# A change to a kernel

A Trainium2 kernel in Tile. Each change is traced through the code before it is run; then its result is given, and at the end why.

## The inputs

From the reference program:

~~~python
D_MODEL = 1024
BATCH = 1
SEQ = 512
DEPTH = 2
CHUNK = 64
EPS = 1e-6
ROPE_THETA = 10000.0
N_BRANCH = 3
GM_GROUPS = 4
GM_GROUP_DIM = 128
GM_WIDTH = GM_GROUPS * GM_GROUP_DIM
GM_BLOCK = 128
ATT_HEADS = 4
ATT_HEAD_DIM = 128
ATT_WIDTH = ATT_HEADS * ATT_HEAD_DIM
IDX_HEADS = 8
IDX_DIM = 64
TOPK_MAX = 256
Q_BLOCK = 128
LRU_BLOCKS = 8
LRU_BLOCK_DIM = 64
LRU_WIDTH = LRU_BLOCKS * LRU_BLOCK_DIM
LRU_CONV = 4
LRU_C = 8.0
FFN_DIM = 2816
FFN_CONV = 3
IN_SIZES = (GM_WIDTH, GM_WIDTH, ATT_WIDTH, ATT_WIDTH, ATT_WIDTH,
            IDX_HEADS * IDX_DIM, IDX_DIM, IDX_HEADS, LRU_WIDTH, LRU_WIDTH)
IN_SPLITS = tuple(int(v) for v in np.cumsum(IN_SIZES)[:-1])
D_IN = int(sum(IN_SIZES))
BRANCH_WIDTH = 512
kernel_name = 'hybrid_gmlp_dsa_rglru_convffn_block'
_first_inputs = setup_inputs
_narrow_inputs = setup_inputs
~~~

The reference program's inputs, by name, type and shape:

~~~text
x: float32 [1, 512, 1024]
c: float32 [1, 1024]
w_mod: float32 [2, 1024, 6144]
b_mod: float32 [2, 6144]
g_pre1: float32 [2, 1024]
g_post1: float32 [2, 1024]
w_in: float32 [2, 1024, 4168]
gm_v_g: float32 [2, 512]
gm_w_s: float32 [2, 4, 128, 128]
gm_b_s: float32 [2, 4, 128]
lru_conv_w: float32 [2, 4, 512]
lru_conv_b: float32 [2, 512]
lru_w_r: float32 [2, 8, 64, 64]
lru_b_r: float32 [2, 512]
lru_w_i: float32 [2, 8, 64, 64]
lru_b_i: float32 [2, 512]
lru_lam: float32 [2, 512]
w_branch: float32 [2, 3, 512, 1024]
w_gate: float32 [2, 1024, 3072]
b_gate: float32 [2, 3072]
w_o: float32 [2, 1024, 1024]
g_pre2: float32 [2, 1024]
g_post2: float32 [2, 1024]
ffn_w_up: float32 [2, 1024, 5632]
ffn_conv_w: float32 [2, 3, 5632]
ffn_conv_b: float32 [2, 5632]
ffn_w_down: float32 [2, 2816, 1024]
~~~

## The kernel

This version passes the check below. Parts that the changes do not touch are left out, as marked.

~~~python
from contextlib import ExitStack
import numpy as np
import concourse.bass as bass
import concourse.tile as tile
from concourse import mybir
from concourse._compat import with_exitstack
F32 = mybir.dt.float32
F32R = mybir.dt.float32r
I32 = mybir.dt.int32
AF = mybir.ActivationFunctionType
ALU = mybir.AluOpType
AX = mybir.AxisListType
P = 128
D = 1024
KT = D // P
SEQ = 512
TB = SEQ // P
DEPTH = 2
FFN = 2816
FT = FFN // P
EPS = 1e-6
NEG = -1.0e30
TOPK = 128
C_Q, C_K, C_V, C_QI, C_KI, C_WI, C_LX, C_LG = 1024, 1536, 2048, 2560, 3072, 3136, 3144, 3656
O_CW, O_CB, O_BR, O_BI, O_LAM, O_GV, O_BG, O_FW, O_FB, O_WI, O_SH = (
    0, 16, 20, 24, 28, 32, 36, 60, 192, 236, 300)
NCOL = 316
# ... lines 28 to 35 stand in the diff
        for p in range(4):
            r += [("gate", b, 2 * p), ("gate", b, 2 * p + 1), ("br", b, p)]
        return r
    n += branch(2)
    n += [("v", t) for t in range(4)]
    for j in range(4):
        n += [("k", j), ("q", j)]
    n += branch(0) + branch(1)
    n += [("wo", k) for k in range(KT)]
    for j in range(FT):
        n += [("up", j), ("up", FT + j)]
    n += [("dn", k) for k in range(FT)]
    return n
UNITS = unit_names()
NU = len(UNITS)
@with_exitstack
def trunk_kernel(ctx: ExitStack, tc: tile.TileContext, x, cc, wm, wu, cp, rows, gmw, gmb, lruw, cst, out):
    nc = tc.nc
# ... lines 54 to 61 stand in the diff
    pp = ctx.enter_context(tc.tile_pool(name="pp", bufs=8, space=bass.MemoryType.PSUM))
    dp = ctx.enter_context(tc.tile_pool(name="dp", bufs=1, space=bass.MemoryType.DRAM))
    ctx.enter_context(tc.manual_schedule())
    V, A_, G_, T_ = nc.vector, nc.scalar, nc.gpsimd, nc.tensor
    cnt = [0]
    def nm(s):
        cnt[0] += 1
        return f"{s}_{cnt[0]}"
    def S(dt=F32, shape=None):
        return sp.tile(shape or [P, 512], dt, tag="S", name=nm("s"), bufs=NS)
    def small(w=8, dt=F32):
        return sp.tile([P, w], dt, tag="sm", name=nm("sm"), bufs=40)
    def bank(shape=None):
        return pp.tile(shape or [P, 512], F32, tag="ps", name=nm("ps"))
    def act(o, i, f, bias=0.0, scale=1.0, acc=None):
        if acc is None:
            A_.activation(o, i, f, bias=bias, scale=scale)
        else:
            A_.activation(o, i, f, bias=bias, scale=scale, accum_out=acc)
    def copy(o, i, scale=1.0):
        A_.activation(o, i, AF.Copy, scale=scale)
    def tt(o, a, b, op, eng=None):
        (eng or V).tensor_tensor(o, a, b, op)
    def ts(o, a, s1, s2, op0, op1=None, eng=None):
        if op1 is None:
            (eng or V).tensor_scalar(o, a, s1, None, op0=op0)
        else:
            (eng or V).tensor_scalar(o, a, s1, s2, op0=op0, op1=op1)
    def stt(o, a, s, b, op0, op1):
        V.scalar_tensor_tensor(o, a, s, b, op0=op0, op1=op1)
# ... lines 92 to 101 stand in the diff
            self.nd = 0
            self.ncv = 0
            self.hold = None
            self.st = {}
# ... lines 106 to 112 stand in the diff
                self.nd += 1
        def conv(self, upto):
            lim = (self.cur if self.hold is None else self.hold) + RB
            while self.ncv < min(upto, lim, DEPTH * NU):
                self.dma(self.ncv + 1)
                t = self.st.pop(self.ncv)
                h = wp.tile([P, 1024], F32R, tag="wh", name=nm("wh"), bufs=RB)
# ... lines 120 to 126 stand in the diff
            assert UNITS[self.cur % NU][0] == kind, (UNITS[self.cur % NU], kind)
            self.conv(self.cur + 1 + LA)
            w = self.w.pop(self.cur)
            self.cur += 1
            return w
    W = Stream()
    class Bg:
# ... lines 134 to 141 stand in the diff
                while budget > 0 and t[1] <= self.slot:
                    try:
                        c = next(t[0])
                    except StopIteration:
                        self.tasks.remove(t)
                        break
                    if c < 0:
                        t[1] = self.slot - c
                    else:
                        budget -= c
        def drain(self):
            for t in self.tasks:
                for _ in t[0]:
                    pass
            self.tasks = []
        def finish(self, gen):
            for t in list(self.tasks):
                if t[0] is gen:
                    for _ in gen:
# ... lines 161 to 184 stand in the diff
    cos_i, sin_i = ks[:, K_CI:K_CI + 512], ks[:, K_SI:K_SI + 512]
    craw = one.tile([P, KT], F32, name="craw")
# ... lines 187 to 192 stand in the diff
    G_.memset(bias0, 0.0)
    G_.memset(bias0[0:64, 64:128], NEG)
    xd = dp.tile([TB, P, D], F32, name="xd")
    mod = {}
# ... lines 197 to 238 stand in the diff
        hT[0] = one.tile([P, KT, 512], F32R, tag="hh", name=nm("hh"))
        hT[1] = one.tile([P, KT, 512], F32R, tag="hl", name=nm("hl"))
    def sumsq(srcs):
        s = small(2)
# ... lines 243 to 254 stand in the diff
            sl = slice(hf * 512, (hf + 1) * 512)
            stt(t, xs[hf], y, mod["A", s][:, sl], M, M)
            tt(t, t, mod["B", s][:, sl], AD, G_)
            xa.append(t)
        return xa
    def norm_out(tb, xa):
        for hf in range(2):
            p = bank([P, 4, P])
            for i in range(4):
                T_.transpose(p[:, i, :], xa[hf][:, i * P:(i + 1) * P], ident)
            oh = hT[0][:, hf * 4:hf * 4 + 4, tb * P:(tb + 1) * P]
# ... lines 266 to 277 stand in the diff
        for _ in range(n):
            w = W.get(kind)
            p = bank()
            cm(p, w, 0, 256)
            us.append((w, p))
        return us
    def finish_halves(us):
        for w, p in us:
            cm(p, w, 256, 256)
            carry.append(p)
    def col(kind, budget=2.0):
        if carry:
            p = carry.pop(0)
            return p
        p = bank()
        w = W.get(kind)
        cm(p, w)
        return p
# ... lines 296 to 356 stand in the diff
        copy(r[64:128], p[0:64])
        d = S()
        tt(d, p, cs, M)
        tt(r, r, sn, M, G_)
        tt(d, d, r, AD, G_)
        return d
    def indexer(qi, kih, wi, res):
        for i in (3, 2, 1):
            n = P * (i + 1)
            acc = S()
            for h in range(8):
                p = bank()
                mm(p[:, :n], qi[h // 2][:, i * P:(i + 1) * P], kih[h % 2][:, :n], True, True)
                if h == 0:
                    r = acc
# ... lines 372 to 387 left out
            cur = sc
            for it in range(TOPK // 8):
                m = m8[:, it * 8:it * 8 + 8]
                V.max(m, cur[:, :n])
                if it < TOPK // 8 - 1:
                    V.match_replace(wk[:, :n], m, cur[:, :n], -3.0e38)
                cur = wk
                yield 1.2 * n / 512
            t = m8[:, TOPK - 1:TOPK]
            need = small(1)
            V.tensor_scalar(junk2[:, :TOPK], m8, t, None, op0=ALU.is_equal, op1=AD, accum_out=need)
            eq = S()
            gt = S()
            ts(eq[:, :n], sc[:, :n], t, None, ALU.is_equal)
            ts(gt[:, :n], sc[:, :n], t, 1.0, ALU.is_gt, SU)
            V.tensor_tensor_scan(wk[:, :n], eq[:, :n], eq[:, :n], 0.0, AD, ALU.max)
            yield 1.4
            stt(wk[:, :n], wk[:, :n], need, eq[:, :n], ALU.is_le, M)
            tt(gt[:, :n], gt[:, :n], wk[:, :n], AD)
            b = S()
# ... lines 408 to 415 stand in the diff
                mm(p, wts[wi_][:, t * P:(t + 1) * P], xc[t], True, True)
                o = S()
                act(o, p, AF.Sigmoid, bias=lw[:, ob + t:ob + t + 1])
                lst.append(o)
            yield 0.1
        sp8, sp4 = softplus(lw)
        aa = []
        for t in range(4):
            tt(ii[t], ii[t], xc[t], M, G_)
            a = S()
            act(a, rr[t], AF.Exp, scale=sp8[:, t:t + 1])
            act(rr[t], rr[t], AF.Tanh, scale=sp4[:, t:t + 1])
            aa.append(a)
            yield 0.5
        for t in range(4):
            V.tensor_scalar(rr[t], rr[t], 1e-34, None, op0=ALU.max)
            act(rr[t], rr[t], AF.Sqrt)
            yield 0.5
        for t in range(4):
            stt(rr[t], aa[t], 1.0, rr[t], AD, M)
# ... lines 436 to 442 stand in the diff
        na = small(4)
        V.tensor_scalar(na, lam, -1.0, None, op0=M)
        tt(na, na, lam, ALU.min)
        e = small(4)
        act(e, na, AF.Exp)
        z = small(4)
        V.tensor_scalar(z, e, 2.0, None, op0=AD)
        V.reciprocal(z, z)
        tt(z, z, e, M)
        z2 = small(4)
        tt(z2, z, z, M)
        s = small(4)
        V.memset(s, 2.0 / 17)
        for k in (15, 13, 11, 9, 7, 5, 3, 1):
            tt(s, s, z2, M)
            V.tensor_scalar(s, s, 2.0 / k, None, op0=AD)
        tt(s, s, z, M)
        m = small(4)
        V.tensor_scalar(m, lam, -1.0, 0.0, op0=M, op1=ALU.max)
        tt(s, s, m, AD)
        s8, s4 = small(4), small(4)
        V.tensor_scalar(s8, s, -8.0, None, op0=M)
        V.tensor_scalar(s4, s, 4.0, None, op0=M)
        return s8, s4
    def ln_tok(g):
        st = small(6)
        V.bn_stats(st, g)
# ... lines 470 to 479 stand in the diff
                mm(p[:, n, :], vh[n][:, g * P:(g + 1) * P], ws[:, g * P:(g + 1) * P], True, True)
            t = S(shape=[P, 4, P])
            bb = bs[:, g * P:(g + 1) * P][:, None, :].to_broadcast([P, 4, P])
            stt(t, p, lw[:, O_GV + g:O_GV + g + 1], bb, M, AD)
            t2 = t.rearrange("p a b -> p (a b)")
            tt(t2, t2, u[g], M, G_)
            yh, yl = S(F32R), S(F32R)
# ... lines 487 to 496 stand in the diff
            mx = small(1)
            V.tensor_tensor_reduce(s[:, :n], p[:, :n], bias[i][:, :n], P ** -0.5, -3.0e38, AD, ALU.max, mx)
            nmx = small(1)
            V.tensor_scalar(nmx, mx, -1.0, None, op0=M)
            sm = small(1)
            act(s[:, :n], s[:, :n], AF.Exp, bias=nmx, acc=sm)
# ... lines 503 to 566 stand in the diff
        xc = []
        for t in range(4):
            p = col("lx")
            o = S()
            c = lambda tap: lw[:, O_CW + tap * 4 + t:O_CW + tap * 4 + t + 1]
            act(o, p, AF.Identity, bias=lw[:, O_CB + t:O_CB + t + 1], scale=c(3))
            for d in (1, 2, 3):
# ... lines 574 to 583 stand in the diff
            act(o, p, AF.Gelu_apprx_tanh)
            gl.append(o)
            B.pump(3.0)
        ws, bs = S(), S()
        nc.sync.dma_start(ws, gmw[l])
        V.memset(ws[64:128].rearrange("p (g t) -> p g t", g=4)[:, :, 0:64], 0.0)
        srcb = gmb[l]
        nc.sync.dma_start(bs, bass.AP(tensor=srcb.tensor, offset=srcb.offset, ap=[[0, P], [1, 512]]))
# ... lines 592 to 603 stand in the diff
        vh = []
        for p in tok_units("gv"):
# ... lines 606 to 633 stand in the diff
            for pr in range(4):
                th = []
                for j in (2 * pr, 2 * pr + 1):
                    p = col("gate")
                    t = S()
                    act(t, p, AF.Tanh, bias=bg2[:, b * 8 + j:b * 8 + j + 1], scale=0.5)
                    th.append(t)
# ... lines 641 to 653 stand in the diff
                    else:
                        stt(th[i], th[i], 1.0, p, AD, M)
                        tt(m[j], m[j], th[i], AD, None if last else G_)
                    if last:
                        a, c = S(F32R), S(F32R)
                        copy(a, m[j], 0.5)
                        stt(c, m[j], 0.5, a.bitcast(F32), M, SU)
# ... lines 661 to 667 stand in the diff
            o = S()
            copy(o, p)
# ... lines 670 to 683 stand in the diff
            B.drain()
            return yb
        branch(1, get_yb, False, True, 2.5)
        B.drain()
        xs = []
        for tb in range(TB):
            xs.append([S(), S()])
# ... lines 691 to 703 stand in the diff
            c = lambda tap: lw[:, O_FW + tap * 44 + j:O_FW + tap * 44 + j + 1]
            act(o, p, AF.Identity, bias=lw[:, O_FB + j:O_FB + j + 1], scale=c(2))
            for d in (1, 2):
                stt(o[:, d:], p[:, :512 - d], c(2 - d), o[:, d:], M, AD)
            return o
        for j in range(FT):
            zg = conv3(col("up"), j)
            act(zg, zg, AF.Silu)
            B.pump(1.3)
            zv = conv3(col("up"), FT + j)
            tt(zg, zg, zv, M, G_)
            aj.append(zg)
            B.pump(1.3)
        B.drain()
        def act_split(k):
            yh, yl = S(F32R), S(F32R)
            split(yh, yl, aj[k])
            aj[k] = None
            return yh, yl
        pre = {}
        def hl_of(k):
            for kk in range(k, min(k + 2, FT)):
# ... lines 726 to 753 stand in the diff
    w_o, up, dn = a["w_o"], a["ffn_w_up"], a["ffn_w_down"]
    wu = np.zeros((DEPTH, NU, P, 1024), f)
    def tile_of(w):
        return w.reshape(KT, P, P).transpose(1, 0, 2).reshape(P, 1024)
    def pair_of(w):
        return w.reshape(2, P, 512).transpose(1, 0, 2).reshape(P, 1024)
    for l in range(DEPTH):
        wi = w_in[l]
        for i, u in enumerate(UNITS):
            k, j = u[0], u[1]
            if k in ("lx", "lg", "gu", "q", "k"):
                c0 = {"lx": C_LX, "lg": C_LG, "gu": 0, "q": C_Q, "k": C_K}[k] + j * P
                wu[l, i] = tile_of(wi[:, c0:c0 + P])
            elif k == "qi":
                w = wi[:, C_QI + j * P:C_QI + (j + 1) * P].reshape(D, 2, 2, 32).transpose(0, 2, 1, 3)
# ... lines 769 to 773 left out
            elif k in ("gv", "v"):
                c0 = 512 if k == "gv" else C_V
                wu[l, i] = pair_of(wi[j * 256:(j + 1) * 256, c0:c0 + 512])
            elif k == "gate":
                c0 = j * D + u[2] * P
# ... lines 779 to 784 left out
            elif k == "up":
                wu[l, i] = tile_of(up[l][:, j * P:(j + 1) * P])
            elif k == "dn":
                wu[l, i] = dn[l][j * P:(j + 1) * P]
    cp = np.zeros((DEPTH, P, NCOL), f)
    def cols(v):
        return v.reshape(-1, P).T
    for l in range(DEPTH):
        c = cp[l]
        c[:, O_CW:O_CW + 16] = cols(a["lru_conv_w"][l])
        c[:, O_CB:O_CB + 4] = cols(a["lru_conv_b"][l])
        c[:, O_BR:O_BR + 4] = cols(a["lru_b_r"][l])
        c[:, O_BI:O_BI + 4] = cols(a["lru_b_i"][l])
        c[:, O_LAM:O_LAM + 4] = cols(a["lru_lam"][l])
        c[:, O_GV:O_GV + 4] = cols(a["gm_v_g"][l])
        c[:, O_BG:O_BG + 24] = cols(a["b_gate"][l])
# ... lines 801 to 806 stand in the diff
        for i, n in enumerate(("g_pre1", "g_post1", "g_pre2", "g_post2")):
            rows[l * 10 + 6 + i] = a[n][l]
    gmw = a["gm_w_s"].transpose(0, 3, 1, 2).reshape(DEPTH, P, 512)
    gmb = a["gm_b_s"].reshape(DEPTH, 512)
    lruw = np.zeros((DEPTH, 2, P, 4, P), f)
    for i, n in enumerate(("lru_w_r", "lru_w_i")):
        w = a[n].reshape(DEPTH, 4, 2, 64, 64)
        for e in range(2):
            lruw[:, i, e * 64:(e + 1) * 64, :, e * 64:(e + 1) * 64] = w[:, :, e].transpose(0, 2, 1, 3)
    lruw = lruw.reshape(DEPTH, 2, P, 512)
    k = np.zeros((P, NCST), f)
# ... lines 818 to 822 left out
    for oc, os_, dim, idx in ((K_CA, K_SA, 128, p % 64), (K_CI, K_SI, 64, p % 32)):
# ... lines 824 to 835 left out
def kernel(**inputs):
# ... lines 837 to 841 left out
    for n in _INS:
        a = np.ascontiguousarray(laid[n])
        arrays[f"in_{n}_dram"] = a
        args.append(nc.dram_tensor(f"in_{n}_dram", a.shape, mybir.dt.from_np(a.dtype), kind="ExternalInput").ap())
    args.append(nc.dram_tensor("out_0_dram", (TB, P, D), F32, kind="ExternalOutput").ap())
# ... lines 847 to 850 left out
~~~

## The check

Each version is built for the chip and then run in the instruction-level simulator with its race detector on. The run must end, and the outputs must be finite and agree with the reference within bounds. A version can fail by a data race, a semaphore race, a deadlock, NaN or inf, wrong values, a read of memory that it has not written, or a refusal by the build. The simulator fills memory that was never written with NaN and refuses most reads of bytes that still belong to an earlier tile. Tile gives a tile its slot at its first write; tiles of one tag take their slots in the order in which the code first writes them, while other ready work may be reordered; a deadlock over slots is found when the kernel is built.

## Change 1, to the kernel above

~~~diff
--- before.py
+++ after.py
@@ -28,8 +28,9 @@
 K_ID, K_ONE, K_M, K_CA, K_SA, K_CI, K_SI = 0, 128, 256, 258, 770, 1282, 1794
 NCST = 2306
 def unit_names():
-    n = [("qi", j) for j in range(4)] + [("ki", 0)]
-    n += [("lx", j) for j in range(4)] + [("lg", j) for j in range(4)]
+    n = [("lx", j) for j in range(4)]
+    n += [("qi", j) for j in range(4)] + [("ki", 0)]
+    n += [("lg", j) for j in range(4)]
     n += [("gv", t) for t in range(4)] + [("gu", j) for j in range(4)]
     def branch(b):
         r = []
@@ -54,8 +55,9 @@
     RB = 5
     LA = 3
     NS = 39
-    TAIL = 3
-    NHALF = 2
+    NST = 6
+    TAIL = 4
+    NHALF = 3
     one = ctx.enter_context(tc.tile_pool(name="one", bufs=1))
     wp = ctx.enter_context(tc.tile_pool(name="wp", bufs=1))
     sp = ctx.enter_context(tc.tile_pool(name="sp", bufs=1))
@@ -92,10 +94,19 @@
     M, AD, SU = ALU.mult, ALU.add, ALU.subtract
     def mm(o, l, r, start, stop):
         T_.matmul(o, l, r, start=start, stop=stop)
-    def mm3(o, lh, ll, rh, rl, start, stop):
+    def mm3(o, l, r, start, stop):
+        (lh, ll), (rh, rl) = l, r
         T_.matmul(o, lh, rh, start=start, stop=False)
         T_.matmul(o, ll, rh, start=False, stop=False)
         T_.matmul(o, lh, rl, start=False, stop=stop)
+    class Weight:
+        def __init__(self, hi, lo):
+            self.hi, self.lo = hi, lo
+        def __call__(self, c0, n):
+            if len(self.hi) == 1:
+                return self.hi[0][:, c0:c0 + n], self.lo[0][:, c0:c0 + n]
+            i, c = divmod(c0, 512)
+            return self.hi[i][:, c:c + n], self.lo[i][:, c:c + n]
     class Stream:
         def __init__(self):
             self.cur = 0
@@ -106,7 +117,7 @@
             self.w = {}
         def dma(self, upto):
             while self.nd < min(upto, DEPTH * NU):
-                t = wp.tile([P, 1024], F32, tag="wst", name=nm("wst"), bufs=4)
+                t = wp.tile([P, 1024], F32, tag="wst", name=nm("wst"), bufs=NST)
                 l, u = divmod(self.nd, NU)
                 nc.sync.dma_start(t, wu[l, u])
                 self.st[self.nd] = t
@@ -120,7 +131,22 @@
                 lo = wp.tile([P, 1024], F32R, tag="wl", name=nm("wl"), bufs=RB)
                 copy(h, t)
                 tt(lo, t, h.bitcast(F32), SU)
-                self.w[self.ncv] = (h, lo)
+                self.w[self.ncv] = Weight([h], [lo])
+                self.ncv += 1
+                self.dma(self.ncv + 4)
+        def extra(self, n):
+            for _ in range(n):
+                self.dma(self.ncv + 1)
+                t = self.st.pop(self.ncv)
+                hs, ls = [], []
+                for i in range(2):
+                    h, lo = S(F32R), S(F32R)
+                    sl = slice(i * 512, (i + 1) * 512)
+                    copy(h, t[:, sl])
+                    tt(lo, t[:, sl], h.bitcast(F32), SU, G_)
+                    hs.append(h)
+                    ls.append(lo)
+                self.w[self.ncv] = Weight(hs, ls)
                 self.ncv += 1
                 self.dma(self.ncv + 4)
         def get(self, kind):
@@ -134,8 +160,8 @@
         def __init__(self):
             self.tasks = []
             self.slot = 0
-        def add(self, gen):
-            self.tasks.append([gen, 0])
+        def add(self, gen, first=False):
+            self.tasks.insert(0 if first else len(self.tasks), [gen, 0])
         def pump(self, budget):
             self.slot += 1
             for t in list(self.tasks):
@@ -161,24 +187,12 @@
                         pass
                     self.tasks.remove(t)
     B = Bg()
-    def rsqrt(h, n=1):
-        i = small(n, I32)
-        V.tensor_scalar(i, h.bitcast(I32), 1, None, op0=ALU.arith_shift_right)
-        y = small(n)
-        V.tensor_scalar(y.bitcast(I32), i, -1.0, float(0x5F375A86 - 0x00400000 - (1 << 31)), op0=M, op1=AD)
-        for _ in range(3):
-            t = small(n)
-            if n == 1:
-                stt(t, y, h, y, M, M)
-            else:
-                tt(t, y, h, M)
-                tt(t, t, y, M)
-            y2 = small(n)
-            stt(y2, t, 1.5, y, SU, M)
-            y = y2
+    def rsqrt(h):
+        y = small(1)
+        G_.tensor_tensor(y, h, mhalf, ALU.pow)
         return y
     ks = one.tile([P, NCST], F32, name="ks")
-    nc.sync.dma_start(ks, cst)
+    nc.sync.dma_start(ks[:, :K_CA], cst[:, :K_CA])
     ident = ks[:, K_ID:K_ID + P]
     ones = ks[:, K_ONE:K_ONE + P]
     cos_a, sin_a = ks[:, K_CA:K_CA + 512], ks[:, K_SA:K_SA + 512]
@@ -187,6 +201,8 @@
     nc.sync.dma_start(craw, cc)
     cact = one.tile([P, KT], F32, name="cact")
     act(cact, craw, AF.Silu)
+    mhalf = one.tile([P, 1], F32, name="mhalf")
+    G_.memset(mhalf, -0.5)
     junk = one.tile([P, 512], F32, name="junk")
     junk2 = one.tile([P, TOPK], F32, name="junk2")
     bias0 = one.tile([P, P], F32, name="bias0")
@@ -197,42 +213,51 @@
     def row(t, r, half):
         src = rows[r, half * 512:(half + 1) * 512]
         nc.sync.dma_start(t, bass.AP(tensor=src.tensor, offset=src.offset, ap=[[0, P], [1, 512]]))
+    def mod_row(l, v, acc, hf, o):
+        kind = v % 3
+        sl = slice(hf * 512, (hf + 1) * 512)
+        b = S()
+        row(b, l * 10 + v, hf)
+        g = None
+        if kind:
+            g = S()
+            row(g, l * 10 + 6 + (v // 3) * 2 + (kind - 1), hf)
+        p = bank()
+        mm(p, ones, acc[:, sl], True, True)
+        if kind == 0:
+            tt(o[:, sl], p, b, AD)
+        else:
+            if kind == 1:
+                stt(b, p, 1.0, b, AD, AD)
+            else:
+                tt(b, p, b, AD)
+            tt(o[:, sl], b, g, M, G_)
+    def mod_acc(acc, t, k):
+        if k == 0:
+            ts(acc, t, cact[:, 0:1], None, M)
+        else:
+            stt(acc, t, cact[:, k:k + 1], acc, M, AD)
     def mod_task(l, v, key):
         st = {}
         def load(k):
-            t = wp.tile([P, 1024], F32, tag="ms", name=nm("ms"), bufs=2)
+            t = wp.tile([P, 1024], F32, tag="wst", name=nm("ms"), bufs=NST)
             nc.sync.dma_start(t, wm[l, k * P:(k + 1) * P, v * D:(v + 1) * D])
             st[k] = t
         load(0)
         acc = one.tile([P, 1024], F32, tag="acc", name=nm("acc"))
+        yield -1
         for k in range(KT):
             if k + 1 < KT:
                 load(k + 1)
-            t = st.pop(k)
-            if k == 0:
-                ts(acc, t, cact[:, 0:1], None, M)
-            else:
-                stt(acc, t, cact[:, k:k + 1], acc, M, AD)
+            mod_acc(acc, st.pop(k), k)
             yield 1.2
-        kind = v % 3
-        o = one.tile([P, 1024], F32, tag="BAG"[kind], name=nm("mod"))
+            yield -1
+        yield -2
+        o = one.tile([P, 1024], F32, tag="BAG"[v % 3], name=nm("mod"))
         for hf in range(2):
-            sl = slice(hf * 512, (hf + 1) * 512)
-            b = S()
-            row(b, l * 10 + v, hf)
-            p = bank()
-            mm(p, ones, acc[:, sl], True, True)
-            if kind == 0:
-                tt(o[:, sl], p, b, AD)
-            else:
-                g = S()
-                row(g, l * 10 + 6 + (v // 3) * 2 + (kind - 1), hf)
-                if kind == 1:
-                    stt(b, p, 1.0, b, AD, AD)
-                else:
-                    tt(b, p, b, AD)
-                tt(o[:, sl], b, g, M, G_)
+            mod_row(l, v, acc, hf, o)
             yield 0.7
+            yield -1
         mod[key] = o
     hT = [None, None]
     def new_h():
@@ -243,12 +268,11 @@
         for i, a in enumerate(srcs):
             act(junk, a, AF.Square, acc=s[:, i:i + 1])
         h0 = small(1)
-        ts(h0, s[:, 0:1], 0.5 / D, 0.5 * EPS, M, AD)
+        ts(h0, s[:, 0:1], 1.0 / D, EPS, M, AD)
         h = small(1)
-        stt(h, s[:, 1:2], 0.5 / D, h0, M, AD)
+        stt(h, s[:, 1:2], 1.0 / D, h0, M, AD)
         return rsqrt(h)
-    def norm_in(xs, s):
-        y = sumsq(xs)
+    def norm_in(xs, y, s):
         xa = []
         for hf in range(2):
             t = S()
@@ -266,12 +290,11 @@
             ol = hT[1][:, hf * 4:hf * 4 + 4, tb * P:(tb + 1) * P]
             copy(oh, p)
             tt(ol, p, oh.bitcast(F32), SU)
+    def hs(k, c0, n):
+        return hT[0][:, k, c0:c0 + n], hT[1][:, k, c0:c0 + n]
     def cm(ps, w, c0=0, n=512):
-        wh, wl = w
-        hh, hl = hT
         for k in range(KT):
-            mm3(ps[:, c0:c0 + n], wh[:, k * P:(k + 1) * P], wl[:, k * P:(k + 1) * P],
-                hh[:, k, c0:c0 + n], hl[:, k, c0:c0 + n], k == 0, k == KT - 1)
+            mm3(ps[:, c0:c0 + n], w(k * P, P), hs(k, c0, n), k == 0, k == KT - 1)
     carry = []
     def start_halves(kind, n):
         us = []
@@ -296,61 +319,61 @@
     def split(o_h, o_l, src, eng=None):
         copy(o_h, src)
         tt(o_l, src, o_h.bitcast(F32), SU, eng)
-    def boundary(xs_of, s, kind):
-        pend = None
-        us = []
-        for tb in range(TB):
-            xa = norm_in(xs_of(tb), s)
-            if pend is not None:
-                norm_out(*pend)
-            pend = (tb, xa)
-        us = start_halves(kind, NHALF)
-        norm_out(*pend)
-        finish_halves(us)
-    def tok_phase(kind, nk, hl_of, post, s, nxt):
+    def tok_phase(kind, nk, hl_of, xs, g, s, nxt, store=None):
         ps = [[bank() for _ in range(2)] for _ in range(TB)]
         for k in range(nk - TAIL):
             a = hl_of(k)
-            wh, wl = W.get(kind)
+            w = W.get(kind)
             for tb in range(TB):
                 tsl = slice(tb * P, (tb + 1) * P)
                 for hf in range(2):
-                    fs = slice(hf * 512, (hf + 1) * 512)
-                    mm3(ps[tb][hf], a[0][:, tsl], a[1][:, tsl], wh[:, fs], wl[:, fs], k == 0, False)
+                    mm3(ps[tb][hf], (a[0][:, tsl], a[1][:, tsl]), w(hf * 512, 512), k == 0, False)
         W.hold = W.cur
         ws = [(hl_of(k), W.get(kind)) for k in range(nk - TAIL, nk)]
-        pend = []
         if nxt:
+            W.conv(W.cur + 1)
+            W.extra(NHALF - 1)
             new_h()
-        for tb in range(TB):
+        og, y1, y2, xa = {}, {}, {}, {}
+        def mms(tb):
             tsl = slice(tb * P, (tb + 1) * P)
             for hf in range(2):
-                fs = slice(hf * 512, (hf + 1) * 512)
-                for i, (a, (wh, wl)) in enumerate(ws):
-                    mm3(ps[tb][hf], a[0][:, tsl], a[1][:, tsl], wh[:, fs], wl[:, fs], False, i == TAIL - 1)
-            xs = post(tb, ps[tb])
+                for i, (a, w) in enumerate(ws):
+                    mm3(ps[tb][hf], (a[0][:, tsl], a[1][:, tsl]), w(hf * 512, 512), False, i == TAIL - 1)
+        def s1(tb):
+            og[tb] = []
+            for hf in range(2):
+                t = S()
+                tt(t, ps[tb][hf], g[:, hf * 512:(hf + 1) * 512], M)
+                og[tb].append(t)
+            y1[tb] = sumsq(ps[tb])
+        def s2(tb):
+            for hf in range(2):
+                stt(xs[tb][hf], og[tb][hf], y1[tb], xs[tb][hf], M, AD)
+                if store is not None:
+                    nc.sync.dma_start(store[tb, :, hf * 512:(hf + 1) * 512], xs[tb][hf])
+            del og[tb]
             if nxt:
-                xa = norm_in(xs, s)
-                if pend:
-                    norm_out(*pend.pop())
-                pend.append((tb, xa))
-            W.conv(W.cur + LA)
+                y2[tb] = sumsq(xs[tb])
+        def s3(tb):
+            xa[tb] = norm_in(xs[tb], y2[tb], s)
+        def s4(tb):
+            norm_out(tb, xa.pop(tb))
+        for tb in range(TB):
+            mms(tb)
+            if nxt and tb >= 2:
+                s4(tb - 2)
+            s1(tb)
+            if nxt and tb >= 1:
+                s3(tb - 1)
+            s2(tb)
         W.hold = None
-        del ws, ps
         if nxt:
+            s3(TB - 1)
+            s4(TB - 2)
             us = start_halves(nxt, NHALF)
-            norm_out(*pend.pop())
+            s4(TB - 1)
             finish_halves(us)
-    def residual(tb, ps, xs, g):
-        og = []
-        for hf in range(2):
-            t = S()
-            tt(t, ps[hf], g[:, hf * 512:(hf + 1) * 512], M)
-            og.append(t)
-        y = sumsq(ps)
-        for hf in range(2):
-            stt(xs[hf], og[hf], y, xs[hf], M, AD)
-        return xs
     def rope(p, cs, sn):
         r = S()
         copy(r[0:64], p[64:128])
@@ -408,8 +431,9 @@
             ts(b[:, :n], gt[:, :n], -NEG, None, M)
             res[i] = b
             yield 1.4
-    def lru(l, xc, lw, wts, res):
+    def lru(l, xc, lw, wts, gl, res):
         rr, ii = [], []
+        yield -2
         for t in range(4):
             for wi_, ob, lst in ((0, O_BR, rr), (1, O_BI, ii)):
                 p = bank()
@@ -436,7 +460,15 @@
             tt(ii[t], ii[t], rr[t], M)
             yield 1.2
             V.tensor_tensor_scan(xc[t], aa[t], ii[t], 0.0, M, AD)
-            res.append(xc[t])
+            yield 0.6
+        while len(gl) < 4:
+            yield -1
+        for t in range(4):
+            tt(xc[t], xc[t], gl[t], M)
+            yh, yl = S(F32R), S(F32R)
+            split(yh, yl, xc[t], G_)
+            res.append((yh, yl))
+            gl[t] = None
             yield 0.6
     def softplus(lw):
         lam = lw[:, O_LAM:O_LAM + 4]
@@ -470,10 +502,16 @@
         mv = small(2)
         V.bn_aggr(mv, st)
         h = small(1)
-        ts(h, mv[:, 1:2], 0.5, 0.5 * EPS, M, AD)
+        V.tensor_scalar(h, mv[:, 1:2], EPS, None, op0=AD)
         y = rsqrt(h)
         ts(g, g, mv[:, 0:1], y, SU, M)
     def gmlp_mix(lw, vh, u, ws, bs, res):
+        for o in vh:
+            ln_tok(o)
+            yield 1.2
+        while len(u) < 4:
+            yield -1
+        yield -2
         for g in range(4):
             p = bank([P, 4, P])
             for n in range(4):
@@ -487,10 +525,12 @@
             split(yh, yl, t2, G_)
             res.append((yh, yl))
             yield 0.7
-    def attention(hd, q, k, v, bias, res):
-        o = bank()
-        for i in range(TB):
+    def attention(qk, v, bias, res):
+        pairs = [(hd, i) for hd in range(4) for i in range(TB)]
+        st, o = {}, {}
+        def score(hd, i):
             n = P * (i + 1)
+            q, k = qk[hd]
             p = bank()
             mm(p[:, :n], q[:, i * P:(i + 1) * P], k[:, :n], True, True)
             s = S()
@@ -503,64 +543,57 @@
             r = small(1)
             V.reciprocal(r, sm)
             ts(s[:, :n], s[:, :n], r, None, M, eng=G_)
-            yield 0.8 * n / 512 + 0.3
-            yield -1
+            st[hd, i] = s
+            if i == TB - 1:
+                qk[hd] = None
+        def flip(hd, i):
+            s = st.pop((hd, i))
+            n = P * (i + 1)
             pt = bank()
             for kb in range(i + 1):
                 T_.transpose(pt[:, kb * P:(kb + 1) * P], s[:, kb * P:(kb + 1) * P], ident)
             sT = S()
             copy(sT[:, :n], pt[:, :n])
+            st[hd, i] = sT
+        def values(hd, i):
+            sT = st.pop((hd, i))
+            if i == 0:
+                o[hd] = bank()
+            for kb in range(i + 1):
+                mm(o[hd][:, i * P:(i + 1) * P], v[kb][:, hd * P:(hd + 1) * P], sT[:, kb * P:(kb + 1) * P],
+                   kb == 0, kb == i)
+            if i == TB - 1:
+                yh, yl = S(F32R), S(F32R)
+                p = o.pop(hd)
+                copy(yh, p)
+                tt(yl, p, yh.bitcast(F32), SU)
+                res[hd] = (yh, yl)
+        for n in range(len(pairs) + 3):
+            if n < len(pairs):
+                while len(qk) <= pairs[n][0]:
+                    yield -1
+                if pairs[n][1] == 0:
+                    yield -2
+                score(*pairs[n])
+            if 2 <= n < len(pairs) + 2:
+                flip(*pairs[n - 2])
+            if n >= 3:
+                values(*pairs[n - 3])
+            yield 1.0
             yield -1
-            for kb in range(i + 1):
-                mm(o[:, i * P:(i + 1) * P], v[kb][:, hd * P:(hd + 1) * P], sT[:, kb * P:(kb + 1) * P],
-                   kb == 0, kb == i)
-        yh, yl = S(F32R), S(F32R)
-        copy(yh, o)
-        tt(yl, o, yh.bitcast(F32), SU)
-        res[hd] = (yh, yl)
-        yield 0.6
-    def layer(l):
-        L = {}
-        lw = one.tile([P, NCOL], F32, tag="lw", name=nm("lw"))
-        nc.sync.dma_start(lw, cp[l])
+    def mods(l, lst):
+        for v, key in lst:
+            yield from mod_task(l, v, key)
+    def layer(l, lw):
+        if lw is None:
+            lw = one.tile([P, NCOL], F32, tag="lw", name=nm("lw"), bufs=2)
+            nc.sync.dma_start(lw, cp[l])
         bg2 = one.tile([P, 24], F32, tag="bg2", name=nm("bg2"))
         V.tensor_scalar(bg2, lw[:, O_BG:O_BG + 24], 0.5, None, op0=M)
         wih = one.tile([P, 64], F32R, tag="wih", name=nm("wih"))
         wil = one.tile([P, 64], F32R, tag="wil", name=nm("wil"))
         copy(wih, lw[:, O_WI:O_WI + 64])
         tt(wil, lw[:, O_WI:O_WI + 64], wih.bitcast(F32), SU)
-        if l == 0:
-            B.add(mod_task(0, 2, ("G", 0)))
-            B.add(mod_task(0, 4, ("A", 1)))
-            B.add(mod_task(0, 3, ("B", 1)))
-        else:
-            B.add(mod_task(l, 2, ("G", 0)))
-            B.add(mod_task(l, 4, ("A", 1)))
-            B.add(mod_task(l, 3, ("B", 1)))
-        mods = B.tasks
-        B.tasks = []
-        qi = []
-        for j in range(4):
-            qi.append(rope(col("qi"), cos_i, sin_i))
-            B.pump(2.0)
-        kr = rope(col("ki"), cos_i, sin_i)
-        pw = bank([P, TB, 8])
-        for tb in range(TB):
-            for k in range(KT):
-                mm3(pw[:, tb, :], hT[0][:, k, tb * P:(tb + 1) * P], hT[1][:, k, tb * P:(tb + 1) * P],
-                    wih[:, k * 8:k * 8 + 8], wil[:, k * 8:k * 8 + 8], k == 0, k == KT - 1)
-        wi = one.tile([P, TB, 8], F32, tag="wi", name=nm("wi"))
-        V.tensor_copy(wi, pw)
-        kih = []
-        for e in range(2):
-            t = S()
-            act(t, kr, AF.Identity, scale=ks[:, K_M + e:K_M + e + 1])
-            kih.append(t)
-        bias = {0: bias0}
-        idx = indexer(qi, kih, wi, bias)
-        del qi, kih, kr
-        B.add(idx)
-        B.pump(2.0)
         lrw = [S(), S()]
         for i in range(2):
             nc.sync.dma_start(lrw[i], lruw[l, i])
@@ -574,10 +607,31 @@
                 stt(o[:, d:], p[:, :512 - d], c(3 - d), o[:, d:], M, AD)
             xc.append(o)
             B.pump(2.5)
-        hc = []
-        B.add(lru(l, xc, lw, lrw, hc))
+        yc, gl = [], []
+        B.add(lru(l, xc, lw, lrw, gl, yc))
         del xc, lrw
-        gl = []
+        qi = []
+        for j in range(4):
+            qi.append(rope(col("qi"), cos_i, sin_i))
+            B.pump(2.0)
+        kr = rope(col("ki"), cos_i, sin_i)
+        pw = bank([P, TB, 8])
+        for tb in range(TB):
+            for k in range(KT):
+                mm3(pw[:, tb, :], hs(k, tb * P, P), (wih[:, k * 8:k * 8 + 8], wil[:, k * 8:k * 8 + 8]),
+                    k == 0, k == KT - 1)
+        wi = one.tile([P, TB, 8], F32, tag="wi", name=nm("wi"))
+        V.tensor_copy(wi, pw)
+        kih = []
+        for e in range(2):
+            t = S()
+            act(t, kr, AF.Identity, scale=ks[:, K_M + e:K_M + e + 1])
+            kih.append(t)
+        bias = {0: bias0}
+        idx = indexer(qi, kih, wi, bias)
+        del qi, kih, kr
+        B.add(idx)
+        B.pump(2.0)
         for t in range(4):
             p = col("lg")
             o = S()
@@ -592,12 +646,11 @@
         def tok_units(kind):
             ps = [bank() for _ in range(TB)]
             for t in range(4):
-                wh, wl = W.get(kind)
+                w = W.get(kind)
                 for tb in range(TB):
                     for i in range(2):
                         k = 2 * t + i
-                        mm3(ps[tb], hT[0][:, k, tb * P:(tb + 1) * P], hT[1][:, k, tb * P:(tb + 1) * P],
-                            wh[:, i * 512:(i + 1) * 512], wl[:, i * 512:(i + 1) * 512], k == 0, k == KT - 1)
+                        mm3(ps[tb], hs(k, tb * P, P), w(i * 512, 512), k == 0, k == KT - 1)
                 if t < 3:
                     B.pump(3.0)
             return ps
@@ -606,28 +659,17 @@
             o = S()
             act(o, p, AF.Gelu_apprx_tanh)
             vh.append(o)
-        for o in vh:
-            ln_tok(o)
-        u = []
+        u, ya = [], []
+        mix = gmlp_mix(lw, vh, u, ws, bs, ya)
+        B.add(mix, True)
         for t in range(4):
             p = col("gu")
             o = S()
             act(o, p, AF.Gelu_apprx_tanh)
             u.append(o)
             B.pump(3.0)
-        ya = []
-        mix = gmlp_mix(lw, vh, u, ws, bs, ya)
-        B.tasks.insert(0, [mix, 0])
         del vh, u, ws, bs
-        B.drain()
-        yc = []
-        for t in range(4):
-            tt(hc[t], hc[t], gl[t], M)
-            yh, yl = S(F32R), S(F32R)
-            split(yh, yl, hc[t])
-            yc.append((yh, yl))
-        del hc, gl
-        B.tasks.extend(mods)
+        B.add(mods(l, ((2, ("G", 0)), (4, ("A", 1)), (3, ("B", 1)))))
         m = [None] * 8
         mh = [None] * 8
         def branch(b, ys, first, last, budget):
@@ -641,13 +683,12 @@
                     B.pump(budget)
                 if callable(ys):
                     ys = ys()
-                wh, wl = W.get("br")
+                w = W.get("br")
                 for i in range(2):
                     j = 2 * pr + i
                     p = bank()
                     for k in range(4):
-                        o = (i * 4 + k) * P
-                        mm3(p, wh[:, o:o + P], wl[:, o:o + P], ys[k][0], ys[k][1], k == 0, k == 3)
+                        mm3(p, w((i * 4 + k) * P, P), ys[k], k == 0, k == 3)
                     if first:
                         m[j] = S()
                         stt(m[j], th[i], 1.0, p, AD, M)
@@ -661,7 +702,11 @@
                         mh[j] = (a, c)
                         m[j] = None
                 B.pump(budget)
-        branch(2, yc, True, False, 2.5)
+        def get_yc():
+            while len(yc) < 4:
+                B.pump(10.0)
+            return yc
+        branch(2, get_yc, True, False, 2.5)
         del yc[:]
         v = []
         for p in tok_units("v"):
@@ -670,14 +715,14 @@
             v.append(o)
         yb = [None] * 4
         B.finish(idx)
+        qk = []
+        B.add(attention(qk, v, bias, yb), True)
         for j in range(4):
             kk = rope(col("k"), cos_a, sin_a)
             B.pump(2.0)
-            qq = rope(col("q"), cos_a, sin_a)
-            B.add(attention(j, qq, kk, v, bias, yb))
-            del qq, kk
+            qk.append((rope(col("q"), cos_a, sin_a), kk))
             B.pump(2.0)
-        v = None
+        v = kk = None
         branch(0, ya, False, False, 2.5)
         del ya[:]
         def get_yb():
@@ -691,13 +736,11 @@
             src = x if l == 0 else xd
             for hf in range(2):
                 nc.sync.dma_start(xs[tb][hf], src[tb, :, hf * 512:(hf + 1) * 512])
-        tok_phase("wo", KT, lambda k: mh[k], lambda tb, ps: residual(tb, ps, xs[tb], mod["G", 0]), 1, "up")
+        tok_phase("wo", KT, lambda k: mh[k], xs, mod["G", 0], 1, "up")
         del mh[:]
-        mods = [mod_task(l, 5, ("G", 1))]
+        B.add(mods(l, ((5, ("G", 1)),)))
         if l + 1 < DEPTH:
-            mods += [mod_task(l + 1, 1, ("A", 0)), mod_task(l + 1, 0, ("B", 0))]
-        for g in mods:
-            B.add(g)
+            B.add(mods(l + 1, ((1, ("A", 0)), (0, ("B", 0)))))
         aj = []
         def conv3(p, j):
             o = S()
@@ -726,28 +769,64 @@
                 if kk not in pre:
                     pre[kk] = act_split(kk)
             return pre.pop(k)
-        def post2(tb, ps):
-            r = residual(tb, ps, xs[tb], mod["G", 1])
-            dst = out if l == DEPTH - 1 else xd
-            for hf in range(2):
-                nc.sync.dma_start(dst[tb, :, hf * 512:(hf + 1) * 512], r[hf])
-            return r
-        tok_phase("dn", FT, hl_of, post2, 0, "qi" if l + 1 < DEPTH else None)
-    xs0 = []
-    for tb in range(TB):
-        xs0.append([S(), S()])
-        for hf in range(2):
-            nc.sync.dma_start(xs0[tb][hf], x[tb, :, hf * 512:(hf + 1) * 512])
-    for _ in mod_task(0, 1, ("A", 0)):
-        pass
-    for _ in mod_task(0, 0, ("B", 0)):
-        pass
+        last = l == DEPTH - 1
+        tok_phase("dn", FT, hl_of, xs, mod["G", 1], 0, None if last else "lx", out if last else xd)
+    def big(tag, n):
+        return wp.tile([P, 1024], F32, tag=tag, name=nm("m0"), bufs=n)
+    m0 = {}
+    for i, v in enumerate((1, 0)):
+        for k in range(KT):
+            n = i * KT + k
+            t = big("wst", NST) if n < NST else big("wh", RB) if n < NST + RB else big("wl", RB)
+            nc.sync.dma_start(t, wm[0, k * P:(k + 1) * P, v * D:(v + 1) * D])
+            m0[v, k] = t
+        if i == 0:
+            xs0 = []
+            for tb in range(TB):
+                xs0.append([S(), S()])
+                for hf in range(2):
+                    nc.sync.dma_start(xs0[tb][hf], x[tb, :, hf * 512:(hf + 1) * 512])
+            lw0 = one.tile([P, NCOL], F32, tag="lw", name=nm("lw"), bufs=2)
+            nc.sync.dma_start(lw0, cp[0])
+    acc = one.tile([P, 1024], F32, tag="acc", name=nm("acc"))
+    for k in range(KT):
+        mod_acc(acc, m0.pop((1, k)), k)
+    oa = one.tile([P, 1024], F32, tag="A", name=nm("mod"))
+    for hf in range(2):
+        mod_row(0, 1, acc, hf, oa)
+    accb = one.tile([P, 1024], F32, tag="acc", name=nm("acc"))
+    ys = [sumsq(xs0[tb]) for tb in range(TB)]
+    for hf in range(2):
+        for tb in range(TB):
+            stt(xs0[tb][hf], xs0[tb][hf], ys[tb], oa[:, hf * 512:(hf + 1) * 512], M, M)
+    for k in range(KT):
+        mod_acc(accb, m0.pop((0, k)), k)
+    W.dma(LA)
+    nc.sync.dma_start(ks[:, K_CA:], cst[:, K_CA:])
+    W.conv(LA)
     new_h()
-    W.conv(LA)
-    boundary(lambda tb: xs0[tb], 0, "qi")
-    xs0 = None
+    pc = bank()
+    hb = []
+    def turn(k):
+        p = bank([P, TB, P])
+        hf, c = divmod(k * P, 512)
+        for tb in range(TB):
+            T_.transpose(p[:, tb, :], xs0[tb][hf][:, c:c + P], ident)
+        hb.append(p)
+    for k in range(KT - 1):
+        turn(k)
+    for k in range(KT):
+        mm(pc[:, k:k + 1], accb[:, k * P:(k + 1) * P], ones[:, 0:1], True, True)
+    bc = small(8)
+    tt(bc, pc[:, :8], lw0[:, O_SH:O_SH + 8], AD)
+    turn(KT - 1)
+    for k in range(KT):
+        p = hb[k].rearrange("p a b -> p (a b)")
+        act(hT[0][:, k, :], p, AF.Identity, bias=bc[:, k:k + 1])
+        stt(hT[1][:, k, :], p, bc[:, k:k + 1], hT[0][:, k, :].bitcast(F32), AD, SU)
+    del hb, xs0, m0
     for l in range(DEPTH):
-        layer(l)
+        layer(l, lw0 if l == 0 else None)
 def lay_out(a):
     f = np.float32
     w_in, w_gate, w_br = a["w_in"], a["w_gate"], a["w_branch"]
@@ -801,6 +880,7 @@
         c[:, O_FW:O_FW + 132] = cols(a["ffn_conv_w"][l])
         c[:, O_FB:O_FB + 44] = cols(a["ffn_conv_b"][l])
         c[:, O_WI:O_WI + 64] = w_in[l][:, C_WI:C_WI + 8].reshape(KT, P, 8).transpose(1, 0, 2).reshape(P, 64)
+        c[:, O_SH:O_SH + 8] = cols(a["b_mod"][l][:D])
     rows = np.zeros((DEPTH * 10, D), f)
     for l in range(DEPTH):
         rows[l * 10:l * 10 + 6] = a["b_mod"][l].reshape(6, D)
~~~

### Trace

**Step 1. The hunks in order.**
- `unit_names`: "lx" moves ahead of "qi"; "lg" stays after "ki".
- Constants: `NST = 6` for tag "wst", `TAIL` 3 to 4, `NHALF` 2 to 3.
- `mm3` takes pairs. `Weight` wraps one 1024-wide tile or two 512-wide tiles. `extra` converts stream units into "S" tiles.
- `Bg.add` can insert at the front.
- `rsqrt` becomes a GpSimd `pow` with `mhalf`. `ks` is loaded in two parts.
- `mod_row` and `mod_acc` are split out. `mod_task` moves its loads from tag "ms" to "wst" and yields -1 and -2.
- `sumsq` and `ln_tok` use the full scale. `norm_in` receives `y`.
- `tok_phase` is rebuilt as mms/s1/s2/s3/s4; `residual` and `boundary` go.
- `lru`, `gmlp_mix` and `attention` become waiting tasks. `mods` chains mod tasks.
- `layer` is reordered, "lw" gets two buffers, and the FFN adds mod tasks through `mods`.
- The prologue borrows "wst", "wh" and "wl" slots and builds `hT` by transpose with a column bias.
- `O_SH` columns are filled in `lay_out`.

**Step 2. Unit order.** `layer` calls `col("lx")` four times, then "qi", "ki", "lg", `tok_units("gv")`, "gu". The list gives the same order. At the layer change `tok_phase` starts "lx", and three halves of four units fit. The assertion in `get` holds.

**Step 3. Held weights.** Does `TAIL = 4` exceed `RB = 5`? At the hold, `lim = hold + 5`. Four tail `get` calls leave `cur = hold+4` and `ncv = hold+5`, so `W.conv(W.cur + 1)` does nothing. `W.extra(2)` then converts units cur+1 and cur+2 into eight "S" tiles. The later `conv` reaches cur+3, by which point `mms` has read all four tail weights. This closes for "wh" and "wl". For two-tile weights `divmod(c0, 512)` with c0 = k*128 gives i = 0 for k 0..3 and 1 for k 4..7, so no slice crosses a tile.

**Step 4. PSUM in `tok_phase`.** All eight banks belong to `ps`. `s4(0)` runs after `mms(2)`, and `s1(0)` and `s1(1)` have already read four banks for the last time, so two transpose banks exist. At the end, three half banks plus two for `s4(3)` fit. The halves read columns 0:256, which `s4(0)` and `s4(1)` wrote.

**Step 5. Prologue banks.** `turn(0..6)` writes seven banks and `pc` the eighth. `turn(7)` needs a ninth. `tt(bc, pc[:, :8], ...)` stands before `turn(KT - 1)` and is the last access to `pc`, so its slot frees. The 16 modulation tiles fill 6 + 5 + 5 slots exactly. `accb` is first written after `mod_row(0, 1, acc, hf, oa)` has read `acc` for both halves, so the single "acc" slot passes on.

**Step 6. Prologue values.** `mm(pc[:, k:k+1], accb[...], ones[:, 0:1])` sums over partitions into a column. Adding `lw0[:, O_SH:...]` supplies b_mod's first D values, laid out by `cols`. The later `start=True` matmuls clear only written-bits of the bank, as the Trainium skill's PSUM page states, and each column is a finished group. The `stt` has one PSUM tensor input. `ks[:, K_CA:]` is loaded before the first `rope`; `ident` and `ones` lie below K_CA.

**Step 7. Waiting tasks.** `lru` spins on `len(gl) < 4`, and `gl` has four entries before `get_yc`; setting entries to None keeps the length. `attention` has all four `qk` entries before the drain. `gmlp_mix` has all of `u`. No endless Python loop appears.

**Step 8. Two mod tasks at once.** After "wo", layer 0 executes `B.add(mods(l, ((5, ("G", 1)),)))` and then a second `B.add(mods(l + 1, ...))`. These are two entries in `tasks`, called X and Y. Each `mod_task` creates `one.tile([P, 1024], F32, tag="acc", ...)`, and pool `one` has `bufs=1` with no override. Can both be live? The old task yielded only positive costs, so the first used the whole budget until it ended. The new one yields -1, and `t[1] = self.slot - c` sets it aside for the rest of that pump, letting the loop go on to the next task.

Run by hand with `B.pump(1.3)` in the FFN loop:
- Pump 1, slot s: X loads its tile 0 and yields -1, giving t[1] = s+1. Budget stays 1.3, so Y also loads tile 0 and yields -1.
- Pump 2, slot s+1: X loads tile 1, runs `mod_acc` with k = 0 (first write of acc_X) and yields 1.2. Budget is about 0.1, still positive. X's next yield is -1, so X stops with t[1] = s+2. Y is due with budget 0.1: it loads tile 1 and runs `mod_acc` with k = 0, the first write of acc_Y.
- Pump 3: X runs `stt(acc, t, cact[:, 1:2], acc, ...)` on acc_X.

acc_Y's first write therefore stands in the code between acc_X's k = 0 write and its k = 1 update.

**Step 9. What acc_Y waits for.** Its only slot is acc_X's, which frees after acc_X's last reader, the `mm(p, ones, acc[:, sl], ...)` of X's second half. X must first pass k = 1..7, about pump 9, then `yield -2`, then two `mod_row` calls, about pump 13. All those updates are VectorE instructions behind acc_Y's first write, and the Trainium skill gives VectorE a strict FIFO. Under `tc.manual_schedule()` the code order stands: acc_Y's write waits for acc_X's release, and that release waits for instructions queued behind the write. This is a cycle.

**Step 10. Could reordering save it?** If ready work of X passed the blocked write, Y's "wst" tiles would still stay unread. Y takes a k step only every second pump at first, because its pending -1 sets it aside in the pump between. Its loads 0..3 precede X's load 7, so four of six "wst" slots are pinned while stream units need the rest in code order. A loose scheduler might squeeze through; the pool leaves little room. The body of `manual_schedule` is not printed. Tags "A", "B", "G" are written only at each task's end and add nothing.

**Step 11. Other places.** The three mod tasks before the branches sit in one `mods` chain, so only one "acc" is live there. GpSimd's `pow` on [P, 1] SBUF operands touches no PSUM; the Trainium skill does not say whether the op is accepted. The total of 39 "S" slots with eight extra tiles cannot be formed from the printed lines.

**Step 12. Weighing.** The strongest finding is the single "acc" slot shared by two interleaved tasks in layer 0's FFN. It follows from printed lines and depends on no timing, and would be met while the kernel is built. The `pow` acceptance and the "S" count are only possible faults. The forecast is a slot deadlock reported by the build.

Verdict before the run: it deadlocks (chance of passing: 12 in 100).

### Result

The version deadlocked.

~~~text
DeadlockException: Deadlock detected!
Tile acc_910_4405 (needed by I-4416, InstTensorScalarPtr from kernel.py::89) is waiting for a slot of tag 'acc' of pool 'one' (bufs=1); all of that tag's slots are held by acc_908_4402.
Tile ms_913_4414 (needed by I-4415, InstDMACopy from kernel.py::244) is waiting for a slot of tag 'wst' of pool 'wp' (bufs=6); all of that tag's slots are held by ms_909_4403, ms_912_4411, wst_835_3954, wst_894_4220, wst_898_4251, wst_902_4282.
If the tiles on a line above must be live at the same time, raise bufs= for their tag or give some of them another tag.
  line 927, in kernel: with tile.TileContext(nc) as tc:
~~~

## Trying a fix

Steps 8 and 9 found it: acc_910 is task Y's, acc_908 is X's. On the second line, Y's ms_913 also needs a seventh of six "wst" slots: four stream tiles, ms_909 and ms_912 hold all. The two tasks must run one after the other.

~~~diff
--- before.py
+++ after.py
@@ -739,7 +739,8 @@
         tok_phase("wo", KT, lambda k: mh[k], xs, mod["G", 0], 1, "up")
         del mh[:]
-        B.add(mods(l, ((5, ("G", 1)),)))
+        late = [mods(l, ((5, ("G", 1)),))]
         if l + 1 < DEPTH:
-            B.add(mods(l + 1, ((1, ("A", 0)), (0, ("B", 0)))))
+            late.append(mods(l + 1, ((1, ("A", 0)), (0, ("B", 0)))))
+        B.add(c for g in late for c in g)
         aj = []
         def conv3(p, j):
~~~

One queue entry now runs the three modulation tasks in turn, so "acc" has one live tile and the tasks hold at most two "wst" tiles beside the stream's four, exactly six. Whatever is unfinished ends in `B.drain()` before "dn". The remaining risk lies in code after the old stop: the "S" total of 39 around `extra`, the second layer's order, and the values, none of which the run has reached. These look sound by the printed lines. Chance of passing: 82 in 100.

The patched version passed the check.

The run confirms that one queue entry closes both waits; the patched version was not run on a chip. The patch cures the fault for the check and gives up only the two tasks' interleaving. "The two tasks must run one after the other" is too strong: the message also names more `bufs` or another tag, though whether either would fit is untested. The forecast placed all of `extra` after the old stop, but the first `extra` call, in layer 0's "wo" phase, stands before it; only the later calls were still ahead. The pass covers the forecast's doubts: "S" slots, second layer and values.

## Why change 1 failed

The deciding rule comes from the code and the build's message: the first write to a new tile of a bufs=1 tag waits for the release of the tile before it, so the build deadlocks when that write stands, in the order that its engine keeps, ahead of work that this release needs. Here that work is X's remaining VectorE updates of its `acc`. Before the change `mod_task` yielded only positive costs, and the first task in the queue used up each pump's budget until it ended.

On a chip. The build stops while the instructions are being ordered, so no program exists and nothing reaches a chip.

The trace in hindsight. Steps 8 and 9 decided it and hold; the recount agrees: 1.3 - 1.2 = 0.1 in pump 2, X's k = 7 in pump 9, its second `mod_row` in pump 13.

Step 9 did not foresee the "wst" wait, though step 10 saw that pool's pressure. Step 10's looser scheduler rested on the unprinted `manual_schedule` and was not run.

The patched version keeps the `pow` on GpSimd and the eight extra "S" tiles, so step 11's doubts are settled for the build and the simulator.

To carry over. When a background generator gains a yield that parks it, check whether another queued instance can first-write a tag while earlier tiles hold all of its `bufs` slots and the uses that would free one wait behind that write; two `add` calls can interleave where one chained generator does not.
